# A change to a kernel

A Trainium2 kernel in raw Bass. Each change is traced through the code before it is run; then its result is given, and at the end why.

## The inputs

From the reference program:

~~~python
D_MODEL = 2048
BATCH = 1
SEQ = 256
DEPTH = 1
N_MEM = 256
NORM_EPS = 1e-6
SSD_WIDTH = D_MODEL // 2
SSD_HEAD_DIM = 64
SSD_HEADS = SSD_WIDTH // SSD_HEAD_DIM
SSD_GROUPS = 2
SSD_HEADS_PER_GROUP = SSD_HEADS // SSD_GROUPS
SSD_STATE = 128
SSD_CONV = 4
SSD_CHUNK = 128
SSD_CONV_DIM = SSD_WIDTH + 2 * SSD_GROUPS * SSD_STATE
SSD_IN = SSD_WIDTH + SSD_CONV_DIM + SSD_HEADS
RWKV_WIDTH = D_MODEL - SSD_WIDTH
RWKV_HEAD_DIM = 64
RWKV_HEADS = RWKV_WIDTH // RWKV_HEAD_DIM
RWKV_DECAY_RANK = 96
RWKV_AAA_RANK = 96
RWKV_GATE_RANK = 256
RWKV_IN = 3 * RWKV_WIDTH + RWKV_DECAY_RANK + RWKV_AAA_RANK + RWKV_GATE_RANK
RWKV_LN_EPS = 64e-5
MIX_WIDTH = SSD_WIDTH + RWKV_WIDTH
D_IN = SSD_IN + RWKV_IN
XATTN_HEADS = 4
XATTN_HEAD_DIM = D_MODEL // XATTN_HEADS
D_FF = 4 * D_MODEL
GRID_W = 64
CTX_LEN = 256
D_MIX = D_MODEL
HEAD_DIM = 128
NA_WIDTH = D_MIX // 2
NA_HEADS = NA_WIDTH // HEAD_DIM
NA_KH = 8
NA_KW = 16
FN_WIDTH = D_MIX // 4
FN_GROUPS = 4
HY_ORDER = 2
HY_BANDS = 16
def setup_inputs(seed=0):
    out = dict(first_inputs(seed))
    for name, value in second_inputs(seed + 1).items():
        if name != "x":
            out[name + "_2"] = value
    return out
def setup_inputs(seed=0):
    import zlib
    import numpy as np
    out = dict(_drawn_inputs(seed))
    spreads = {}
    factors = {'norm_mix_g': 2.709,
     'ssd_conv_b': 6.753,
     'ssd_norm_g': 4.999,
     'rwkv_w2': 7.308,
     'rwkv_a0': 4.184,
     'rwkv_k_k': 4.581,
     'rwkv_k_a': 3.123,
     'rwkv_ln_w': 8.0,
     'rwkv_ln_b': 8.0,
     'norm_x_g': 8.0,
     'norm_mem_g': 8.0,
     'norm_ffn_g': 3.398,
     'final_norm_g': 2.852,
     'norm1_g_2': 8.0,
     'norm2_g_2': 21.844,
     'na_rpb_2': 64.0,
     'hy_conv_b_2': 40.078,
     'hy_b1_2': 7.274,
     'hy_b2_2': 8.0,
     'hy_freq_2': 8.0,
     'hy_bias_2': 8.0,
     'mix_norm_g_2': 35.392,
     'ffn_conv_b_2': 24.304,
     'final_norm_g_2': 20.679}
    for name, (base, spread) in spreads.items():
        noise = np.random.default_rng([zlib.crc32(name.encode()), seed]).standard_normal(out[name].shape)
        drawn = base * np.exp(spread * noise) if base else spread * noise
        out[name] = jnp.asarray(drawn.astype(out[name].dtype))
    for name, factor in factors.items():
        out[name] = (out[name] * factor).astype(out[name].dtype)
    return out
~~~

## The kernel

This version passes the check below. Parts that the changes do not touch are left out, as marked.

~~~python
from contextlib import ExitStack
from itertools import accumulate, islice
import concourse.bass as bass
from concourse import mybir
F32 = mybir.dt.float32
F32R = mybir.dt.float32r
ACT = mybir.ActivationFunctionType
ALU = mybir.AluOpType
AX_X = mybir.AxisListType.X
ADD, SUB, MUL, MAX, MIN = ALU.add, ALU.subtract, ALU.mult, ALU.max, ALU.min
P = 128
T = 256
# ... lines 13 to 28 left out
XSC = 512.0 ** -0.5
NSC = 128.0 ** -0.5
# ... lines 31 to 36 left out
MATS = ["ident", "ones", "bones"]
MATS1 = ["cm", "l1", "t1", "t2", "t4", "t8", "t16", "t32", "strict", "incl"]
def offsets(items):
    out, at = {}, 0
# ... lines 41 to 47 left out
    def up(self, *points):
        self.n += self.by
        for point in points:
            self.points[point] = self.n
        return self.sem, self.by
    def at(self, *point):
        return self.sem, self.points.get(point[0] if len(point) == 1 else point, self.by)
# ... lines 55 to 136 left out
def build(nc, A_, out):
    top = ExitStack()
    with top:
# ... lines 140 to 145 left out
        def scope(side="left"):
            st = ExitStack()
            return st, lambda name, shape, dt=F32: st.enter_context(nc.sbuf_tensor(name, shape, dt, side=side))
        base, new = scope()
        PSUM = top.enter_context(nc.psum_tensor("psum", [P, 8, 512], F32))
# ... lines 151 to 155 left out
        MT = new("mats", [P, len(MATS) * P])
# ... lines 157 to 160 left out
        ident, ones, bones = (MT[:, i * P:(i + 1) * P] for i in range(3))
# ... lines 162 to 191 left out
        HD = new("hd", [64, 3, T])
# ... lines 193 to 205 left out
        ST = new("st", [P, 2, 512])
# ... lines 207 to 241 left out
        TM = new("tm4", [P, 8, T])
# ... lines 243 to 246 left out
        SMX = new("sm4", [P, 8, 4])
        MO4 = TM[:, 2:4, :].rearrange("p a t -> p (a t)")
        s5, new = scope()
        KX = new("kx", [P, 16, T])
        VX = new("vx", [P, 2, 2048])
        QT = new("qt", [P, 16, T])
        PT = TM[:, 4:8, :].rearrange("p (a m) t -> p a m t", a=2)
# ... lines 254 to 264 left out
        K2 = new("k2", [P, 8, 512])
# ... lines 266 to 268 left out
        SM6 = new("sm6", [P, 8, 4])
# ... lines 270 to 277 left out
        QT2 = new("q2", [P, 8, T])
        BI = new("bi", [P, 2, 2, T])
        MS = new("ms", [P, 2, T])
        PP = new("pp", [P, 2, 512])
# ... lines 282 to 290 left out
        AB = K2[:, 0:4, :].rearrange("p a n -> p (a n)").rearrange("p (q g t) -> p q g t", q=2, t=T)
        ZK, Q1 = K2[:, 4:6, :], K2[:, 6:8, :]
# ... lines 293 to 317 left out
        res, xat, ctx, ff1, sn = (Stage(count, n) for n in ("res", "xattn", "ctx", "ffn1", "norm2"))
        inn, nat, hyn, fou, mgd, ff2 = (Stage(count, n) for n in ("inner", "na", "hyena", "fourier", "merged", "ffn2"))
# ... lines 320 to 477 left out
        def gemm_wide_p(e, blocks, X, need, carry=None):
# ... lines 479 to 552 left out
        def ada_first_v(e):
            e.wait_ge(*d_mt.at("all"))
            e.reduce_max(CB[:, :], ident.rearrange("p (c r) -> p r c", r=32)[:, 0:2, :], AX_X).then_inc(*ada.v.up("comb"))
# ... lines 556 to 613 left out
        def norm_a(e, s, src, tmp, rs, n_eps, H, gain=None, shift=None, need=None):
# ... lines 615 to 625 left out
            e.activation(rs, PSUM[:, 4, 0:T], ACT.Sqrt, bias=col("eps6"), scale=1.0 / 2048).then_inc(*s.a.up("rt"))
            yield
            yield from normed_a(e, s, tmp, H, gain, shift)
        def normed_a(e, s, tmp, H, gain, shift):
            for g in range(4):
# ... lines 631 to 635 left out
                if shift:
                    for j in range(4):
                        x = e.activation(t[:, j, :], t[:, j, :], ACT.Identity, bias=shift(4 * g + j), scale=gain(4 * g + j))
# ... lines 639 to 713 left out
        def sums_a(e, s, src, tmp, rs, rc=None, weight=None):
# ... lines 715 to 723 left out
            x = e.activation(rs, PSUM[:, 4, 0:T], ACT.Sqrt, bias=col("eps6"), scale=1.0 / 2048)
            if rc is not None:
                x = e.activation(rc, PSUM[:, 5, 0:4], ACT.Sqrt, bias=col("eps6"), scale=1.0 / 2048)
# ... lines 727 to 753 left out
        def x_high(e, g):
            e.wait_ge(*d_x0[g].at("all"))
            for j in range(4 * g, 4 * g + 4):
                x = e.activation(HH[:, j, :], X0[:, j, :], ACT.Copy, scale=col("norm_mix_g", j))
# ... lines 758 to 765 left out
        def mem_high(e, g):
            e.wait_ge(*mm.at("chunk", PL["in_rwkv"][-1][3][g][0]))
            for j in range(4 * g, 4 * g + 4):
                x = e.activation(HH[:, j, :], MX[:, j, :], ACT.Copy, scale=col("norm_mem_g", j))
# ... lines 770 to 824 left out
        def spectrum_v(e):
            d = [HD[:, i, :] for i in range(3)]
            yield
            for layer, bias in enumerate(("hy_b1", "hy_b2")):
                e.wait_ge(*spt.p.at("layer", layer))
                e.tensor_scalar(d[0], PSUM[0:64, 6 + layer, 0:T], col(bias, rows=64), col("hy_freq", rows=64), ADD,
# ... lines 831 to 992 left out
        def ssd_a(e):
            for n, j in enumerate(CONV):
                e.wait_ge(*ssd.v.at("conv", n))
                e.activation(XB[:, j, 3:T + 3], AC[:, j % 2, :], ACT.Silu, bias=col("conv_b", j)).then_inc(*ssd.a.up(("xs", n)))
                yield
            d = [DT[0:16, i, :] for i in range(4)]
            e.activation(d[2][:, 0:1], col("a_log", rows=16), ACT.Exp)
            e.wait_ge(*ssd.v.at("abs"))
            e.activation(d[1], d[1], ACT.Exp, scale=-1.0).then_inc(*ssd.a.up())
            yield
            e.wait_ge(*ssd.a.now())
            e.activation(d[1], d[1], ACT.Ln, bias=col("one", rows=16)).then_inc(*ssd.a.up("ln"))
# ... lines 1005 to 1011 left out
            for c in range(2):
                if c == 0:
                    e.wait_ge(*ssd.v.at("de"))
                    e.activation(DE[:, 0, :], DE[:, 0, :], ACT.Exp)
                    e.activation(DE[:, 1, :], CST[:, 1, :], ACT.Exp).then_inc(*ssd.a.up("de"))
                for b in range(4, 8):
                    h4 = slice(4 * b - 16, 4 * b - 12)
                    e.wait_ge(*ssd.v.at("neg", c, b))
                    e.activation(E[:, h4, :], E[:, h4, :], ACT.Exp).then_inc(*ssd.a.up(("exp", c, b)))
# ... lines 1021 to 1023 left out
                if c == 0:
                    yield
                    for g in range(2):
                        e.wait_ge(*ssd.p.at("st", g))
                        e.activation(ST[:, g, :], PSUM[:, 4 + g, :], ACT.Copy).then_inc(*ssd.a.up(("st", g)))
# ... lines 1029 to 1034 left out
            for g in range(2):
# ... lines 1036 to 1039 left out
                e.activation(RGS[:, g, :], PSUM[:, 4 + g, 0:T], ACT.Sqrt, bias=col("eps6"), scale=1.0 / 512).then_inc(*ssd.a.up(("rg", g)))
# ... lines 1041 to 1044 left out
        def ssd_p(e):
# ... lines 1046 to 1052 left out
            for c in range(2):
                e.transpose(PSUM[:, 4, 32 * c:32 * c + 16], d[0][:, 128 * c:128 * c + 128], ident[0:16, 0:16])
                x = e.transpose(PSUM[:, 4, 32 * c + 16:32 * c + 32], CSR[:, 128 * c:128 * c + 128], ident[0:16, 0:16])
# ... lines 1056 to 1063 left out
            for g in range(2):
                x = e.transpose(PSUM[:, 6, g * 128:g * 128 + 128], XB[:, 8 + g, 3:131], ident)
# ... lines 1066 to 1068 left out
            for c in range(2):
# ... lines 1070 to 1073 left out
                for j in range(8):
                    x = e.transpose(PSUM[:, 4 + 2 * c + j // 4, (j % 4) * 128:(j % 4) * 128 + 128],
                                    XB[:, j, 3 + 128 * c:131 + 128 * c], ident)
# ... lines 1077 to 1079 left out
            for c in range(2):
# ... lines 1081 to 1093 left out
                if c == 0:
                    yield
                    e.wait_ge(*ssd.v.at("xe"))
                    for g in range(2):
                        e.matmul(PSUM[:, 4 + g, :], BM[:, g, :], XE[:, g * 512:g * 512 + 512], start=True,
                                 stop=True).then_inc(*ssd.p.up(("st", g)))
# ... lines 1100 to 1106 left out
                if c == 1:
                    e.wait_ge(*ssd.a.at("st", 1))
# ... lines 1109 to 1114 left out
            for b in range(4, 8):
                for j in (2 * b - 8, 2 * b - 7):
                    for c in range(2):
                        x = e.transpose(PSUM[:, b, (j % 2) * T + 128 * c:(j % 2) * T + 128 * c + 128],
                                        YK[:, c, 128 * j:128 * j + 128], ident)
# ... lines 1120 to 1163 left out
        def mixing_g(e):
            e.tensor_tensor(M1C[:, 1:10, 0:64], M1C[:, 1:10, 0:64], M1C[:, 1:10, 64:128], ADD).then_inc(*rw.g.up())
            e.tensor_tensor(M1C[:, 0, 0:64], ident[:, 0:64], ident[:, 64:128], ADD).then_inc(*rw.g.up("masks"))
# ... lines 1167 to 1367 left out
        def half_a(e, hf):
# ... lines 1369 to 1371 left out
            for j in range(4):
                x = e.activation(LD[:, j, :], two(4)[:, j, :], ACT.Sigmoid, bias=col("w0", p0 + j))
# ... lines 1374 to 1376 left out
            for j in range(4):
                x = e.activation(IC[:, j, :], two(6)[:, j, :], ACT.Sigmoid, bias=col("a0", p0 + j))
# ... lines 1379 to 1381 left out
            for j in range(4):
                x = e.activation(KK[:, j, :], U(8 + p0 + j), ACT.Copy, scale=col("k_k", p0 + j))
# ... lines 1384 to 1389 left out
            for j in range(4):
                x = e.activation(KM[:, j, :], IC[:, j, :], ACT.Identity, scale=col("k_a", p0 + j), bias=OK[:, p0 + j:p0 + j + 1])
# ... lines 1392 to 1394 left out
            e.activation(LD[:, :, :], LD[:, :, :], ACT.Exp).then_inc(*rw.a.up(("eld", hf)))
            yield 0.5
            e.activation(RT[:, :, :], CC[:, :, :], ACT.Exp).then_inc(*rw.a.up(("rt", hf)))
            e.activation(CC[:, :, :], CC[:, :, :], ACT.Exp, scale=-1.0).then_inc(*rw.a.up(("ec", hf)))
# ... lines 1399 to 1405 left out
            for j in range(4):
                x = e.activation(U(p0 + j), U(p0 + j), ACT.Copy, scale=col("r_k", p0 + j))
# ... lines 1408 to 1418 left out
            e.activation(IC[:, :, :], two(6), ACT.Sqrt, bias=col("eps64"), scale=1.0 / 64).then_inc(*rw.a.up(("sd", hf)))
            e.wait_ge(*rw.v.at("normed", hf))
            for j in range(4):
                x = e.activation(LD[:, j, :], LD[:, j, :], ACT.Identity, scale=col("ln_w", p0 + j), bias=col("ln_b", p0 + j))
# ... lines 1423 to 1537 left out
        def pair_p(e, hf, tq):
# ... lines 1539 to 1542 left out
            def turned(b, src, name):
                for j in range(4):
                    x = e.transpose(PSUM[:, b, 128 * j:128 * j + 128], src[:, j, tsl], ident)
# ... lines 1546 to 1619 left out
            outer(1, [(t.Q, natural, t.MB, slot)], (0, 1) if tq else (1,)).then_inc(*rw.p.up(("ym", *key)))
            yield 0.5
            e.wait_ge(*rw.v.at("ym", *key))
            outer(0, [(t.B, natural, t.W, natural), (t.K, natural, t.V, natural)], (0, 1)).then_inc(*rw.p.up(("c", *key)))
            outer(1, [(t.W, natural, t.MB, slot), (t.V, natural, t.MK, slot)], (0, 1)).then_inc(*rw.p.up(("y1", *key)))
            yield 0.5
        def stage(u):
            return STG[:, u % 4 // 2, T * (u % 2):T * (u % 2) + T]
        def xk_evac_v(e, g, q, t, what):
            e.wait_ge(*mm.at("tile", g, q))
            if t > 3:
                e.wait_ge(*d_stg[t % 4].at("kx", t - 4))
            e.tensor_tensor(stage(t), tile_of(g, q), RS2, MUL).then_inc(*ev_v.up((what, g), ("kx", t)))
        def xk_store_a(e, t):
            e.wait_ge(*ev_v.at("kx", t))
            e.dma_start(KXD[:, t, :], stage(t)).then_inc(*d_stg[t % 4].up(("kx", t)))
        def xv_evac_a(e, g, r, bi, n, what):
            u = 2 * bi + r
            e.wait_ge(*mm.at("tile", g, r))
            e.wait_ge(*(d_stg[u % 4].at("vx", u - 4) if u > 3 else d_stg[u].at("kx", 12 + u)))
            e.activation(stage(u), tok_tile(g, r, n), ACT.Copy, scale=RC2[:, 2 * r:2 * r + 1]).then_inc(*ev_a.up((what, g)))
            e.wait_ge(*ev_a.now())
            e.dma_start(VXD[:, r, n * bi:n * bi + n], stage(u)).then_inc(*d_stg[u % 4].up(("vx", u), "all"))
        def mixed_of(g):
            return YS[:, 4 * g:4 * g + 4, :] if g < 2 else UU(4 * g - 8, 4 * g - 4)
        def mix_a(e, g):
            e.wait_ge(*mm.at("chunk", PL["xv"][-1][3][g][0]))
            if g > 1:
                e.wait_ge(*rw.v.at("out", g - 2))
            e.activation(HH[:, 4 * g:4 * g + 4, :], mixed_of(g), ACT.Copy).then_inc(*mx.a.up(("hi", g)))
        def mix_v(e, g):
            e.wait_ge(*mx.a.at("hi", g))
            e.tensor_tensor(HL[:, 4 * g:4 * g + 4, :], mixed_of(g), HH[:, 4 * g:4 * g + 4, :].bitcast(F32), SUB).then_inc(*mx.v.up(("lo", g)))
        def add_v(e, name, g, q, t, what, scale=None):
            e.wait_ge(*mm.at("tile", g, q))
            for n, half in enumerate((second_of(g, q), first_of(g, q))):
                if n:
                    e.wait_ge(*ev_v.now())
                if scale is None:
                    x = e.tensor_tensor(XT[:, t, :], half, XT[:, t, :], ADD)
                else:
                    x = e.scalar_tensor_tensor(XT[:, t, :], half, scale(t), XT[:, t, :], MUL, ADD)
                x.then_inc(*(ev_v.up((what, g), ("x", name, t)) if n else ev_v.up()))
        def first_part_v(e, g, q, t, what):
            e.wait_ge(*mm.at("tile", g, q))
            e.scalar_tensor_tensor(XT[:, t, :], tile_of(g, q), MOD[:, 32 + t, 0:1], XT[:, t, :], MUL, ADD).then_inc(*ev_v.up((what, g)))
        def squares_a(e, name, t, acc, sq, key, gain=None):
            e.wait_ge(*ev_v.at("x", name, t))
            if t > 2:
                e.wait_ge(*res.g.at(key, name, t - 2))
            e.activation(acc if t == 0 else sq[:, t % 2, :], XT[:, t, :], ACT.Square,
                         scale=1.0 if gain is None else gain(t)).then_inc(*res.a.up((key, name, t)))
        def squares_g(e, name, t, acc, sq, key):
            if t:
                e.wait_ge(*res.a.at(key, name, t))
                if t > 1:
                    e.wait_ge(*res.g.at(key, name, t - 1))
                e.tensor_tensor(acc, acc, sq[:, t % 2, :], ADD).then_inc(*res.g.up((key, name, t)))
        def operand_a(e, name, t, gain):
            e.activation(GH[:, t, :], XT[:, t, :], ACT.Copy, scale=col(gain, t)).then_inc(*res.a.up(("hi", name, t)))
        def operand_v(e, name, t, gain):
            e.wait_ge(*res.a.at("hi", name, t))
            e.scalar_tensor_tensor(GL[:, t, :], XT[:, t, :], col(gain, t), GH[:, t, :].bitcast(F32), MUL,
                                   SUB).then_inc(*res.v.up(("lo", name, t)))
        def next_a(e, name, t, gain):
            squares_a(e, name, t, ACC[:, :], SQ2, "acc")
            operand_a(e, name, t, gain)
        def factor_p(e, name, acc, bank=4, key="acc"):
            e.wait_ge(*res.g.at(key, name, 15))
            e.matmul(PSUM[:, bank, 0:T], ones, acc, start=True, stop=True).then_inc(*res.p.up(("ss", key, name)))
        def factor_a(e, name, rs):
            e.wait_ge(*res.p.at("ss", "acc", name))
            e.activation(rs, PSUM[:, 4, 0:T], ACT.Sqrt, bias=col("eps6"), scale=1.0 / 2048).then_inc(*res.a.up(("rt", name)))
        def factor_v(e, name, rs):
            e.wait_ge(*res.a.at("rt", name))
            e.reciprocal(rs, rs).then_inc(*res.v.up(("rs", name)))
        def xhead_p(e, hd):
            for st in range(2):
                u = 2 * hd + st
                e.wait_ge(*ev_v.at("q", 4 * hd + 3))
# ... lines 1700 to 1717 stand in the diff
                dt = 4 * hd + d
                e.wait_ge(*xat.a.at("ptc", 2 * hd + 1))
                if dt > 1:
                    e.wait_ge(*xat.v.at("o", dt - 2))
                for m in range(2):
                    x = e.matmul(PSUM[:, 6 + d % 2, 0:T], VX[:, m, 128 * dt:128 * dt + 128], PT[:, hd % 2, m, :], start=m == 0, stop=m == 1)
                x.then_inc(*xat.p.up(("pv", dt)))
                yield
        def xhead_v(e, hd):
            for st in range(2):
# ... lines 1728 to 1742 stand in the diff
                e.wait_ge(*xat.a.at("oh", dt))
                e.tensor_tensor(HL[:, dt, :], PSUM[:, 6 + d % 2, 0:T], HH[:, dt, :].bitcast(F32), SUB).then_inc(*xat.v.up(("o", dt)))
                yield
        def xhead_a(e, hd):
            if hd == 0:
                product_done(e, "out")
            for st in range(2):
                u = 2 * hd + st
                s = SMX[:, u % 8, :]
# ... lines 1752 to 1765 stand in the diff
                e.wait_ge(*xat.p.at("pv", dt))
                e.activation(HH[:, dt, :], PSUM[:, 6 + d % 2, 0:T], ACT.Copy).then_inc(*xat.a.up(("oh", dt)))
                yield
        def q_evac_v(e, g, q, t, what):
            e.wait_ge(*ev_a.at("q", t))
            e.tensor_tensor(QT[:, t, :], first_of(g, q), QT[:, t, :], ADD).then_inc(*ev_v.up((what, g)))
            if t == 0:
                e.wait_ge(*res.v.at("rs", "out"))
            e.wait_ge(*ev_v.now())
            e.tensor_tensor(QT[:, t, :], QT[:, t, :], RS[:, 0, :], MUL).then_inc(*ev_v.up(("q", t)))
        def q_evac_a(e, g, q, t, what):
            e.wait_ge(*mm.at("tile", g, q))
            e.activation(QT[:, t, :], second_of(g, q), ACT.Copy).then_inc(*ev_a.up(("q", t)))
        def up_evac_v(e, i, g, q, t, what):
            r = RB[:, t % 4, :]
            e.wait_ge(*ev_a.at("up", i, t))
            e.tensor_tensor(r, first_of(g, q), r, ADD).then_inc(*ev_v.up((what, g)))
            if i == 0 and t == 0:
                e.wait_ge(*res.v.at("rs", "xo"))
            e.wait_ge(*ev_v.now())
            e.scalar_tensor_tensor(r, r, 0.0, RS[:, 0, :], MAX, MUL).then_inc(*ev_v.up(("up", i, t)))
        def up_evac_a(e, i, g, q, t, what):
            e.wait_ge(*mm.at("tile", g, q))
            if i == 0 and t == 0:
                xat.ended(e)
            if t > 3:
                e.wait_ge(*ff1.v.at("lo", i, t - 4))
            elif i:
                e.wait_ge(*ff1.v.at("lo", i - 1, 12 + t))
            e.activation(RB[:, t % 4, :], second_of(g, q), ACT.Copy).then_inc(*ev_a.up(("up", i, t)))
        def up_post_a(e, i, t):
            r = RB[:, t % 4, :]
            if t == 0:
                product_done(e, f"dn{i - 1}" if i else "xo")
            e.wait_ge(*ev_v.at("up", i, t))
            e.activation(r, r, ACT.Square).then_inc(*ff1.a.up())
            e.wait_ge(*ff1.a.now())
            e.activation(HH[:, t, :], r, ACT.Copy).then_inc(*ff1.a.up(("hi", i, t)))
        def up_post_v(e, i, t):
            e.wait_ge(*ff1.a.at("hi", i, t))
            e.tensor_tensor(HL[:, t, :], RB[:, t % 4, :], HH[:, t, :].bitcast(F32), SUB).then_inc(*ff1.v.up(("lo", i, t)))
        def both_squares_a(e, t):
            squares_a(e, "dn3", t, ACC[:, :], SQ2, "acc")
            squares_a(e, "dn3", t, AC2[:, :], TM, "acc2", lambda t: col("final_g", t))
        def both_squares_g(e, t):
            squares_g(e, "dn3", t, ACC[:, :], SQ2, "acc")
            squares_g(e, "dn3", t, AC2[:, :], TM, "acc2")
        def mod_gain(e, n, gain, m, c):
            e.wait_ge(*ada.v.at("mod", (m + 15) // 4))
            return e.scalar_tensor_tensor(GS[:, n, :], MOD[:, m:m + 16, c], 1.0, cols_of(gain, 0, 16), ADD, MUL)
        def ctx_gains_v(e):
            mod_gain(e, 0, "norm1_g", 16, 1).then_inc(*ctx.v.up())
            mod_gain(e, 1, "norm1_g", 16, 0).then_inc(*ctx.v.up())
            e.wait_ge(*ctx.v.now())
            e.tensor_tensor(GS[:, 1, :], GS[:, 1, :], cols_of("final_g", 0, 16), MUL).then_inc(*ctx.v.up("gains"))
            e.wait_ge(*ctx.v.now())
        def inner_a(e):
            xa, xb = SQ2[:, 0, :], SQ2[:, 1, :]
            yield from idle(2)
            factor_a(e, "dn3", RS[:, 0, :])
            yield
            e.wait_ge(*inn.v.at("xa"))
            e.activation(xb, xa, ACT.Sqrt, bias=col("eps6"), scale=1.0 / 2048).then_inc(*inn.a.up("xb"))
            yield
            yield from normed_a(e, inn, TM, GH, lambda j: GS[:, 1, j:j + 1], lambda j: MOD[:, j, 0:1])
            for _ in range(4):
                yield
        def inner_v(e):
            rx, xa, xb = RS[:, 0, :], SQ2[:, 0, :], SQ2[:, 1, :]
            yield from idle(2)
            factor_v(e, "dn3", rx)
            yield
            e.wait_ge(*res.v.now())
            e.tensor_tensor(xa, rx, rx, MUL).then_inc(*inn.v.up())
            e.wait_ge(*inn.v.now())
            e.wait_ge(*res.p.at("ss", "acc2", "dn3"))
            e.tensor_tensor(xa, xa, PSUM[:, 5, 0:T], MUL).then_inc(*inn.v.up("xa"))
            e.wait_ge(*inn.a.at("xb"))
            e.reciprocal(xb, xb).then_inc(*inn.v.up())
            e.wait_ge(*inn.v.now())
            e.tensor_tensor(RS[:, 1, :], xb, rx, MUL).then_inc(*inn.v.up())
            e.wait_ge(*inn.v.now())
            product_done(e, "up3")
            yield
            yield from normed_v(e, inn, XT, TM, RS[:, 1, :], GH, GL, None, True)
            for j in range(16):
                x = e.scalar_tensor_tensor(XT[:, j, :], XT[:, j, :], col("final_g", j), rx, MUL, MUL)
                if j % 4 == 3:
                    x.then_inc(*inn.v.up(("x", j // 4)))
                    yield
        def k2_evac_a(e, half, g, q, t, what):
            e.wait_ge(*mm.at("tile", g, q))
            e.activation(K2[:, t, T * half:T * half + T], tile_of(g, q), ACT.Copy).then_inc(*ev_a.up((what, g), ("k2", half)))
        def v2_evac_a(e, half, g, r, bi, n, what):
            e.wait_ge(*mm.at("tile", g, r))
            e.activation(V2[:, 2 * half + r, n * bi:n * bi + n], tok_tile(g, r, n), ACT.Copy).then_inc(*ev_a.up((what, g), ("v2", half)))
        def q2_evac_a(e, g, q, t, what):
            e.wait_ge(*mm.at("tile", g, q))
            e.activation(QT2[:, t, :], tile_of(g, q), ACT.Copy).then_inc(*ev_a.up((what, g), ("q2", t)))
        def fh_evac_a(e, g, q, t, what):
            e.wait_ge(*mm.at("tile", g, q))
            if t == 4:
                e.wait_ge(*fills.at("hpad"))
            e.activation(FT[:, t, :] if t < 4 else HY[:, t - 4, 1:T + 1], tile_of(g, q), ACT.Copy).then_inc(*ev_a.up((what, g), ("fh", t)))
        def na_g(e, h):
            if h == 0:
                product_done(e, "v2x")
                e.dma_start(MS[:, :, :].rearrange("p a t -> p (a t)"), A_["namask"]).then_inc(*d_ms.up("all"))
            if h > 1:
                e.wait_ge(*nat.v.at("s", 2 * (h - 2) + 1))
            e.dma_start(BI[:, h % 2, :, :], A_["bias"][h].rearrange("(a p) t -> p a t", p=P)).then_inc(*d_bi[h % 2].up(("head", h)))
            if h == 0:
                e.wait_ge(*d_ms.at("all"))
            e.wait_ge(*d_bi[h % 2].at("head", h))
# ... lines 1880 to 1899 stand in the diff
                    e.wait_ge(*nat.a.at("ptc", u - 1))
                for k in range(4):
# ... lines 1902 to 1907 stand in the diff
            for k in range(4):
                x = e.matmul(PSUM[:, 6, 0:T], V2[:, k, 128 * h:128 * h + 128], PT2[:, h % 2, k, :], start=k == 0, stop=k == 3)
            x.then_inc(*nat.p.up(("pv", h)))
# ... lines 1911 to 1954 stand in the diff
        def load_spec(e, o):
            e.dma_start(SPEC[:, :, :, :].rearrange("p b c n -> p (b c n)"), SPD[:, 2048 * o:2048 * o + 2048]).then_inc(*d_sp.up(("order", o)))
        def fourier_p(e):
            for g in range(4):
                if g == 0:
                    e.wait_ge(*d_fc.at("all"))
                    e.wait_ge(*ev_a.at("fh", 15))
                if g > 1:
                    e.wait_ge(*fou.a.at("ab", g - 2))
                for tq in range(2):
                    x = e.matmul(PSUM[:, 1 + 2 * (g % 2), T * tq:T * tq + T], FT[:, g, 128 * tq:128 * tq + 128], FC[:, 1024:1280],
                                 start=True, stop=True)
                x.then_inc(*fou.p.up(("ab", g)))
                yield
            for g in range(4):
                if g == 0:
                    e.wait_ge(*fou.a.at("ab", 3))
                if g > 1:
                    e.wait_ge(*fou.a.at("y", g - 2))
                for n in range(4):
                    k, cs = n // 2, n % 2
                    x = e.matmul(PSUM[:, 1 + 2 * (g % 2), 0:T], AB[:, k, g, 128 * cs:128 * cs + 128],
                                 FC[:, 512 * cs + T * k:512 * cs + T * k + T], start=n == 0, stop=n == 3)
                x.then_inc(*fou.p.up(("y", g)))
                yield
        def fourier_a(e):
            for g in range(4):
                e.wait_ge(*fou.p.at("ab", g))
                e.activation(AB[:, :, g, :], PSUM[:, 1 + 2 * (g % 2), :].rearrange("p (q t) -> p q t", q=2), ACT.Copy).then_inc(*fou.a.up(("ab", g)))
                yield
            for g in range(4):
                e.wait_ge(*fou.p.at("y", g))
                e.activation(Y2[:, 8 + g, :], PSUM[:, 1 + 2 * (g % 2), 0:T], ACT.Copy).then_inc(*fou.a.up(("y", g)))
                yield
        def group_a(e, a_, b_, n, bank):
            for k in range(a_, b_, 4):
                if k == 0:
                    e.wait_ge(*nat.a.at("y", 7))
                elif k == 8:
                    e.wait_ge(*fou.a.at("y", 3))
                elif k == 12:
                    e.wait_ge(*hyn.v.at("out", 1, 3))
                if k:
                    e.wait_ge(*mgd.p.at("ss", k - 4))
                e.activation(TMX[:, :, :], Y2[:, k:k + 4, :], ACT.Square).then_inc(*mgd.a.up(("sq", k)))
                yield
            e.wait_ge(*mgd.p.at("ss", b_ - 4))
            if a_:
                e.wait_ge(*mgd.v.at("scaled", a_ - 4))
            e.activation(RG[:, :], PSUM[:, bank, 0:T], ACT.Sqrt, bias=col("eps6"), scale=1.0 / n).then_inc(*mgd.a.up(("rt", a_)))
            yield
        def group_p(e, a_, b_, n, bank):
            for k in range(a_, b_, 4):
                yield
                e.wait_ge(*mgd.a.at("sq", k))
                for j in range(4):
                    x = e.matmul(PSUM[:, bank, 0:T], ones, TMX[:, j, :], start=k == a_ and j == 0, stop=k + j == b_ - 1)
                x.then_inc(*mgd.p.up(("ss", k)))
            yield
        def group_v(e, a_, b_, n, bank):
            for k in range(a_, b_, 4):
                yield
            e.wait_ge(*mgd.a.at("rt", a_))
            e.reciprocal(RG[:, :], RG[:, :]).then_inc(*mgd.v.up())
            e.wait_ge(*mgd.v.now())
            for k in range(a_, b_, 4):
                for j in range(k, k + 4):
                    x = e.scalar_tensor_tensor(Y2[:, j, :], Y2[:, j, :], col("mix_g", j), RG[:, :], MUL, MUL)
                x.then_inc(*mgd.v.up(("scaled", k)))
            yield
        def merged_high(e, k):
            if k < 8:
                e.wait_ge(*mm.at("chunk", PL["fh"][-1][3][k // 2 + 1][0]))
            e.wait_ge(*mgd.v.at("scaled", k))
            e.activation(GH[:, k:k + 4, :], Y2[:, k:k + 4, :], ACT.Copy).then_inc(*mgd.a.up(("hi", k)))
        def merged_low(e, k):
            e.wait_ge(*mgd.a.at("hi", k))
            e.tensor_tensor(GL[:, k:k + 4, :], Y2[:, k:k + 4, :], GH[:, k:k + 4, :].bitcast(F32), SUB).then_inc(*mgd.v.up(("lo", k)))
        def conv_v(e, a_, b_):
            for j in range(a_, b_):
# ... lines 2035 to 2043 left out
        def conv_a(e, a_, b_):
            for j in range(a_, b_):
                e.wait_ge(*hyn.v.at("conv", j))
                e.activation(HY[:, j, 1:T + 1], CA[:, j % 2, :], ACT.Identity, bias=col("hy_cb", j)).then_inc(*hyn.a.up(("conv", j)))
# ... lines 2048 to 2098 left out
        def hyena_p(e):
            yield from idle(4)
            for o in range(2):
# ... lines 2102 to 2105 left out
                for tq in range(2):
                    for j in range(4):
                        x = e.transpose(PSUM[:, 4 + tq, 128 * j:128 * j + 128], HY[:, j, 1 + 128 * tq:129 + 128 * tq], ident)
# ... lines 2109 to 2170 left out
        def gate_post_a(e, i, t):
# ... lines 2172 to 2175 left out
            e.activation(GA[:, t, :], CV[:, t % 2, :], ACT.Gelu_apprx_tanh, bias=col("ff_cb", gt)).then_inc(*ff2.a.up(("gelu", gt)))
# ... lines 2177 to 2215 left out
        def tensor(e):
# ... lines 2217 to 2243 left out
            side.beside(gemm_wide_p(e, PL["xo"][0:2], HX, lambda e, k: e.wait_ge(*xat.v.at("o", 4 * (k // 4) + 3))), 2.0)
# ... lines 2245 to 2247 left out
            side = Side(idle(6), norm_p(e, ctx, TM, lambda e: e.wait_ge(*res.a.at("rt", "xo"))))
            extra = ada_p(e, "ada2", MO4, WA)
            for i in range(4):
                if i == 1:
                    xat.ended(e)
# ... lines 2253 to 2287 left out
            nat.ended(e)
# ... lines 2289 to 2306 left out
        def vector(e):
# ... lines 2308 to 2359 left out
            side = Side(idle(6), norm_v(e, ctx, CX, TM, RS[:, 1, :], CH, CL, lambda j: GS[:, 0, j:j + 1],
# ... lines 2361 to 2396 left out
            nat.ended(e)
# ... lines 2398 to 2425 left out
        def scalar(e):
# ... lines 2427 to 2476 left out
            side = Side(idle(6), norm_a(e, ctx, CX, TM, RS[:, 1, :], "eps6", CH, lambda j: GS[:, 0, j:j + 1],
# ... lines 2478 to 2521 left out
            nat.ended(e)
# ... lines 2523 to 2549 left out
        def gpsimd(e):
# ... lines 2551 to 2575 left out
            e.dma_start(KX[:, :, :], KXD).then_inc(*d_kx.up())
# ... lines 2577 to 2581 left out
            xat.ended(e)
            e.dma_start(CX[:, :, :], A_["ctx"]).then_inc(*d_cx.up("all"))
            for _ in norm_g(e, ctx, TM):
# ... lines 2585 to 2593 left out
            nat.ended(e)
# ... lines 2595 to 2628 left out
def _layout(inp):
# ... lines 2630 to 2703 left out
    st = np.clip(cc - 8, 0, 48)
    inside = (cc[None, :] >= st[:, None]) & (cc[None, :] < st[:, None] + 16)
    dr = row[None, :] - row[:, None] + 7
    dc = np.clip(cc[None, :] - cc[:, None] + 15, 0, 30)
    d["bias"] = np.ascontiguousarray(a["na_rpb_2"][0][:, dr, dc])
# ... lines 2709 to 2727 left out
~~~

## The check

Each version is built for the chip and then run in the instruction-level simulator with its race detector on. The run must end, and the outputs must be finite and agree with the reference within bounds. A version can fail by a data race, a semaphore race, a deadlock, NaN or inf, wrong values, a read of memory that it has not written, or a refusal by the build. The simulator fills memory that was never written with NaN and refuses most reads of bytes that still belong to an earlier tile. The race detector takes semaphore waits and drains, with what follows from them, as order. Queue order serves between TensorE's matmuls and transposes, except in the row-tile case below; on another engine it does not order a compute instruction's write after an earlier compute instruction's read, whatever the distance. It also counts as data races, when nothing orders them, two engines on one PSUM bank and 32-partition quadrant, reads included; two matmuls from different row tiles of one tiling mode into one bank and quadrant; and two Pool instructions in which different Q7 cores both read or both write the same 16 partitions, the cores being counted from each operand's start partition. A wait on an engine's compute instruction covers its earlier compute instructions. Most reads of SBUF or PSUM bytes last written under another tensor's name are refused, padding included.

## Change 1, to the kernel above

~~~diff
--- before.py
+++ after.py
@@ -1700,18 +1700,21 @@
                 if u == 0:
                     e.wait_ge(*d_kx.at("all"))
                     e.wait_ge(*res.a.at("rt", "out"))
-                else:
-                    e.wait_ge(*xat.a.at("e", u - 1))
+                if u > 1:
+                    e.wait_ge(*xat.a.at("e", u - 2))
                 for k in range(4):
-                    x = e.matmul(PSUM[:, 4, 0:T], QT[:, 4 * hd + k, 128 * st:128 * st + 128], KX[:, 4 * hd + k, :], start=k == 0, stop=k == 3)
+                    x = e.matmul(PSUM[:, 4, T * st:T * st + T], QT[:, 4 * hd + k, 128 * st:128 * st + 128], KX[:, 4 * hd + k, :],
+                                 start=k == 0, stop=k == 3)
                 x.then_inc(*xat.p.up(("qk", u)))
                 yield
+            for st in range(2):
+                u = 2 * hd + st
                 p = TM[:, u % 4, :]
                 e.wait_ge(*xat.v.at("p", u))
-                if u:
-                    e.wait_ge(*xat.a.at("ptc", u - 1))
+                if u > 1:
+                    e.wait_ge(*xat.a.at("ptc", u - 2))
                 for m in range(2):
-                    x = e.transpose(PSUM[:, 5, 128 * m:128 * m + 128], p[:, 128 * m:128 * m + 128], ident)
+                    x = e.transpose(PSUM[:, 5, T * st + 128 * m:T * st + 128 * m + 128], p[:, 128 * m:128 * m + 128], ident)
                 x.then_inc(*xat.p.up(("pt", u)))
                 yield
             for d in range(4):
@@ -1728,15 +1731,18 @@
                 u = 2 * hd + st
                 s = SMX[:, u % 8, :]
                 e.wait_ge(*xat.p.at("qk", u))
-                e.reduce_max(s[:, 0:1], PSUM[:, 4, 0:T], AX_X).then_inc(*xat.v.up())
+                e.reduce_max(s[:, 0:1], PSUM[:, 4, T * st:T * st + T], AX_X).then_inc(*xat.v.up())
                 e.wait_ge(*xat.v.now())
                 e.tensor_scalar(s[:, 1:2], s[:, 0:1], -XSC, None, MUL).then_inc(*xat.v.up(("m", u)))
+                yield
+            for st in range(2):
+                u = 2 * hd + st
+                s = SMX[:, u % 8, :]
                 e.wait_ge(*xat.a.at("e", u))
                 e.reciprocal(s[:, 3:4], s[:, 2:3]).then_inc(*xat.v.up())
                 e.wait_ge(*xat.v.now())
                 p = TM[:, u % 4, :]
                 e.tensor_scalar(p, p, s[:, 3:4], None, MUL).then_inc(*xat.v.up(("p", u)))
-                yield
                 yield
             for d in range(4):
                 dt = 4 * hd + d
@@ -1752,14 +1758,16 @@
                 e.wait_ge(*xat.v.at("m", u))
                 if u > 3:
                     e.wait_ge(*xat.p.at("pt", u - 4))
-                e.activation(TM[:, u % 4, :], PSUM[:, 4, 0:T], ACT.Exp, bias=s[:, 1:2], scale=XSC,
+                e.activation(TM[:, u % 4, :], PSUM[:, 4, T * st:T * st + T], ACT.Exp, bias=s[:, 1:2], scale=XSC,
                              accum_out=s[:, 2:3]).then_inc(*xat.a.up(("e", u)))
                 yield
+            for st in range(2):
+                u = 2 * hd + st
                 e.wait_ge(*xat.p.at("pt", u))
                 if hd > 1:
                     e.wait_ge(*xat.p.at("pv", 4 * (hd - 2) + 3))
-                e.activation(PT[:, hd % 2, :, 128 * st:128 * st + 128], PSUM[:, 5, 0:256].rearrange("p (m s) -> p m s", m=2),
-                             ACT.Copy).then_inc(*xat.a.up(("ptc", u)))
+                e.activation(PT[:, hd % 2, :, 128 * st:128 * st + 128],
+                             PSUM[:, 5, T * st:T * st + T].rearrange("p (m s) -> p m s", m=2), ACT.Copy).then_inc(*xat.a.up(("ptc", u)))
                 yield
             for d in range(4):
                 dt = 4 * hd + d
@@ -1880,20 +1888,23 @@
             e.tensor_tensor(BI[:, h % 2, :, :], BI[:, h % 2, :, :], MS[:, :, :], ADD).then_inc(*nat.g.up(("bias", h)))
             for _ in range(8):
                 yield
+        def score_bank(u):
+            return PSUM[:, 4 + 3 * (u % 2), :]
         def na_p(e, h):
             yield
-            for qt in range(2):
-                u = 2 * h + qt
+            for u in (2 * h, 2 * h + 1):
+                qt = u % 2
                 if u == 0:
                     e.wait_ge(*ev_a.at("v2", 1))
                     e.wait_ge(*ev_a.at("k2", 0))
                     e.wait_ge(*ev_a.at("v2", 0))
-                else:
-                    e.wait_ge(*nat.v.at("s", u - 1))
+                if u > 1:
+                    e.wait_ge(*nat.v.at("s", u - 2))
                 e.wait_ge(*ev_a.at("q2", h))
-                e.matmul(PSUM[:, 4, :], QT2[:, h, 128 * qt:128 * qt + 128], K2[:, h, :], start=True, stop=True).then_inc(*nat.p.up(("qk", u)))
-                yield
-                yield
+                e.matmul(score_bank(u), QT2[:, h, 128 * qt:128 * qt + 128], K2[:, h, :], start=True, stop=True).then_inc(*nat.p.up(("qk", u)))
+                yield
+            yield
+            for u in (2 * h, 2 * h + 1):
                 p = PP[:, u % 2, :]
                 e.wait_ge(*nat.v.at("p", u))
                 if u:
@@ -1902,6 +1913,7 @@
                     x = e.transpose(PSUM[:, 5, 128 * k:128 * k + 128], p[:, 128 * k:128 * k + 128], ident)
                 x.then_inc(*nat.p.up(("pt", u)))
                 yield
+            yield
             e.wait_ge(*nat.a.at("ptc", 2 * h + 1))
             if h:
                 e.wait_ge(*nat.a.at("y", h - 1))
@@ -1911,44 +1923,49 @@
             yield
         def na_v(e, h):
             yield
-            for qt in range(2):
-                u = 2 * h + qt
+            for u in (2 * h, 2 * h + 1):
                 p = PP[:, u % 2, :]
                 s = SM6[:, u % 8, :]
                 e.wait_ge(*nat.p.at("qk", u))
                 if u > 1:
                     e.wait_ge(*nat.p.at("pt", u - 2))
-                e.tensor_scalar(p[:, T:512], PSUM[:, 4, T:512], NSC, None, MUL)
+                e.tensor_scalar(p[:, T:512], score_bank(u)[:, T:512], NSC, None, MUL)
                 e.wait_ge(*nat.g.at("bias", h))
-                e.scalar_tensor_tensor(p[:, 0:T], PSUM[:, 4, 0:T], NSC, BI[:, h % 2, qt, :], MUL, ADD).then_inc(*nat.v.up(("s", u)))
+                e.scalar_tensor_tensor(p[:, 0:T], score_bank(u)[:, 0:T], NSC, BI[:, h % 2, u % 2, :], MUL, ADD).then_inc(*nat.v.up(("s", u)))
                 e.wait_ge(*nat.v.now())
                 e.reduce_max(s[:, 0:1], p, AX_X).then_inc(*nat.v.up())
                 e.wait_ge(*nat.v.now())
                 e.tensor_scalar(s[:, 1:2], s[:, 0:1], -1.0, None, MUL).then_inc(*nat.v.up(("m", u)))
                 yield
+            yield
+            for u in (2 * h, 2 * h + 1):
+                p = PP[:, u % 2, :]
+                s = SM6[:, u % 8, :]
                 e.wait_ge(*nat.a.at("e", u))
                 e.reciprocal(s[:, 3:4], s[:, 2:3]).then_inc(*nat.v.up())
                 e.wait_ge(*nat.v.now())
                 e.tensor_scalar(p, p, s[:, 3:4], None, MUL).then_inc(*nat.v.up(("p", u)))
                 yield
-                yield
+            yield
             yield
         def na_a(e, h):
             yield
-            for qt in range(2):
-                u = 2 * h + qt
+            for u in (2 * h, 2 * h + 1):
                 p = PP[:, u % 2, :]
                 s = SM6[:, u % 8, :]
                 e.wait_ge(*nat.v.at("m", u))
                 e.activation(p, p, ACT.Exp, bias=s[:, 1:2], accum_out=s[:, 2:3]).then_inc(*nat.a.up(("e", u)))
                 yield
-                yield
+            yield
+            for u in (2 * h, 2 * h + 1):
+                qt = u % 2
                 e.wait_ge(*nat.p.at("pt", u))
                 if h > 1:
                     e.wait_ge(*nat.p.at("pv", h - 2))
                 e.activation(PT2[:, h % 2, :, 128 * qt:128 * qt + 128], PSUM[:, 5, :].rearrange("p (k s) -> p k s", k=4),
                              ACT.Copy).then_inc(*nat.a.up(("ptc", u)))
                 yield
+            yield
             e.wait_ge(*nat.p.at("pv", h))
             e.activation(Y2[:, h, :], PSUM[:, 6, 0:T], ACT.Copy).then_inc(*nat.a.up(("y", h)))
             yield
~~~

### Trace

1. The diff, hunk by hunk.
 - `xhead_p` scores: the output moves from `PSUM[:, 4, 0:T]` to `PSUM[:, 4, T * st:T * st + T]`. The wait on `xat.a` "e" goes from u-1 to u-2. The loop closes and a second `st` loop opens.
 - `xhead_p` transposes: bank 5 columns `T * st + 128 * m`. The "ptc" wait goes from u-1 to u-2.
 - `xhead_v`: `reduce_max` reads the `st` half of bank 4. The loop is split, with "m" first and "p" second.
 - `xhead_a`: `Exp` reads the `st` half of bank 4. The loop is split, and the copy to `PT` reads the `st` half of bank 5.
 - `na_p`: new `score_bank(u)` gives bank 4 or 7. The "s" wait goes from u-1 to u-2, and the loops are split.
 - `na_v`, `na_a`: loops split, score reads through `score_bank(u)`, yields moved.

2. Shapes and operands of the attention hunk. T is 256, so st=0 takes fp32 columns 0..255 and st=1 takes 256..511. Both lie in one 2 KiB bank of 512 fp32, so no matmul leaves bank 4 and no transpose leaves bank 5 (the highest column is 256+128+128=512). `PSUM[:, 5, T * st:T * st + T].rearrange("p (m s) -> p m s", m=2)` splits 256 into 2x128 and matches the `PT` slice. The operands are legal.

3. Does the second group's `start=True` spoil the first group's scores? Group u=0 runs k=0..3 and closes with `stop=k == 3` before group u=1 starts, as both are on one queue. The Trainium skill's PSUM page says that a first matmul clears the written bits of the whole bank but not the data. Group 0 has no further matmul to add, so its sums stay. The values are safe on this count.

4. Signals in the attention hunk, head 0. PE: qk0, qk1, then pt0 (waits p0), pt1 (waits p1), then pv (waits ptc 1). Vector: m0 (waits qk0), m1 (waits qk1), p0 (waits e0), p1 (waits e1). Scalar: e0 (waits m0), e1 (waits m1), ptc0 (waits pt0), ptc1 (waits pt1). Each wait names something earlier in this order, so no cycle appears. Head 1: qk2 waits e0 and qk3 waits e1, both already issued; e4 in head 2 waits pt0. Yields in the two `st` loops total four on each of the three engines, as before. No deadlock here.

5. Who holds bank 4 at the first trip? Question: can PE write the upper half of bank 4 while Vector reads the lower half?
 - PE issues qk0, ending with `x.then_inc(*xat.p.up(("qk", u)))`, then reaches u=1. `if u > 1:` is false, so no wait on "e" stands. The four matmuls write `PSUM[:, 4, 256:512]`, all 128 partitions.
 - Vector has `e.wait_ge(*xat.p.at("qk", u))` with u=0, then `e.reduce_max(s[:, 0:1], PSUM[:, 4, T * st:T * st + T], AX_X)` reads columns 0..255 of bank 4, all partitions.
 - qk0 precedes both, and no wait in either direction links qk1 with this read. Kept in the split loop, the removed `else: e.wait_ge(*xat.a.at("e", u - 1))` would have held qk1 until `Exp` of u=0, itself behind `reduce_max` through "m", had finished; before the change PE also waited for "p" 0 ahead of qk1, and the split takes that away.
 - The columns are disjoint, but the check counts two engines on one bank and quadrant. The PSUM page likewise guards by bank and quadrant, not address, and reports errors for disjoint columns of one bank. All four quadrants are shared here. This is an unordered pair on every schedule.

6. Could a generator's `yield` between the two score groups order them? `yield` only shares out the emission of instructions on one queue; the printed attention body adds no semaphore wait at it. Interleaved work could carry its own waits in unprinted lines, but none is shown that names this `reduce_max`, "m" 0 or "e" 0. The finding of step 5 stands on the printed lines.

7. Scalar against Vector in the same bank. `Exp` of u=0 waits "m" 0 and reads `PSUM[:, 4, 0:256]`. `reduce_max` of u=1 waits only "qk" 1 and reads `PSUM[:, 4, 256:512]`; Vector's wait on "e" 0 now sits in the second loop, after it. The old order had that wait before the next `reduce_max`. Two engines read bank 4 unordered, which the check counts as well, reads included. `Exp` of u=0 may also meet qk1.

8. A middle trip, head 1, u=2: PE waits `xat.a.at("e", 0)` and writes bank 4 columns 0..255. The `Exp` of u=1 reads columns 256..511. Yet pv of head 0 waits "ptc" 1, which lies after "e" 1 on Scalar, and PE issues pv before qk2, so that pair is ordered. The within-head pair qk3 against `reduce_max` of u=2 repeats step 5: of the `xat` signals, qk3 waits only for "e" 1. It recurs in each of the four heads, the last being u=6 and u=7.

9. Bank 5: pt1 needs "p" 1 and has no "ptc" wait, as u=1. The Scalar copy of u=0 waits only "pt" 0 and reads columns 0..255. pt1 writes 256..511 with "p" 1 possibly already met, since Vector's p1 depends on e1, which precedes ptc0 on Scalar. A third unordered bank pair.

10. `na_p` and its partners. `score_bank(0)` is bank 4 and `score_bank(1)` is bank 7, so qk1 does not share a bank with Vector's reads of u=0. qk2 waits "s" 0, whose wait covers the earlier `tensor_scalar` on Vector. Bank 5 keeps `e.wait_ge(*nat.a.at("ptc", u - 1))`. `PP` slot u%2 is rewritten only after "pt" u-2. Order: qk0, qk1, s/m 0 and 1, e 0 and 1, p, pt0, ptc0, pt1, ptc1, pv; no cycle. Whether unprinted work beside it uses bank 7 cannot be seen. This part alternates banks where the attention part only halves one.

11. Weighing. Values, signals and shapes hold. The first fault met is bank 4 in head 0: the qk1 matmuls against the `reduce_max` of u=0, unordered on every schedule and in all four quadrants. The bank 4 read pair and the bank 5 pair follow it. The forecast is a data race by PSUM bank conflict.

Verdict before the run: it fails with a data race (chance of passing: 3 in 100).

### Result

The version failed with a data race.

~~~text
PsumBankConflict: PSUM bank conflict (core 0): DVE READ(psum) and the earlier PE WRITE(psum) both use PSUM bank 4, partitions 0-31, and nothing orders them: the earlier instruction is PE instruction #6825 and engine DVE is only synchronized with PE instructions through #6821.
Prior Instruction I-9728 :  PE Matmult out=[dt.float32@psum_set+2304:[[4096, 128], [1, 256]]] in=[dt.float32@kx_set+768:[[4096, 128], [1, 256]], dt.float32@qt_set+896:[[4096, 128], [1, 128]]] start_tensor_calc=False stop_tensor_calc=True tile_size=(128, 128) tile_position=(0, 0)  update:S[s_xattn_pe]++1
Current Instruction I-25728 : DVE TensorReduce wait:S[s_xattn_pe]>=1 out=[dt.float32@sm4_set:[[32, 128], [1, 1]]] in=[dt.float32@psum_set+2048:[[4096, 128], [1, 256]]] op=AluOpType.max axis=AxisListType.X  update:S[s_xattn_dve]++1
~~~

## Trying a fix

Step 5 found it: PE #6825 writes psum_set+2304 (bank 4, column 256, qk 1), while the DVE reduce_max of u=0 reads from psum_set+2048, knowing PE through #6821. Steps 7 and 9 name its siblings. Each `st` needs its own bank, 4 or 5, shared by scores and transposes.

~~~diff
--- before.py
+++ after.py
@@ -1704,5 +1704,5 @@
                     e.wait_ge(*xat.a.at("e", u - 2))
                 for k in range(4):
-                    x = e.matmul(PSUM[:, 4, T * st:T * st + T], QT[:, 4 * hd + k, 128 * st:128 * st + 128], KX[:, 4 * hd + k, :],
+                    x = e.matmul(PSUM[:, 4 + st, 0:T], QT[:, 4 * hd + k, 128 * st:128 * st + 128], KX[:, 4 * hd + k, :],
                                  start=k == 0, stop=k == 3)
                 x.then_inc(*xat.p.up(("qk", u)))
@@ -1715,5 +1715,5 @@
                     e.wait_ge(*xat.a.at("ptc", u - 2))
                 for m in range(2):
-                    x = e.transpose(PSUM[:, 5, T * st + 128 * m:T * st + 128 * m + 128], p[:, 128 * m:128 * m + 128], ident)
+                    x = e.transpose(PSUM[:, 4 + st, 128 * m:128 * m + 128], p[:, 128 * m:128 * m + 128], ident)
                 x.then_inc(*xat.p.up(("pt", u)))
                 yield
@@ -1732,5 +1732,5 @@
                 s = SMX[:, u % 8, :]
                 e.wait_ge(*xat.p.at("qk", u))
-                e.reduce_max(s[:, 0:1], PSUM[:, 4, T * st:T * st + T], AX_X).then_inc(*xat.v.up())
+                e.reduce_max(s[:, 0:1], PSUM[:, 4 + st, 0:T], AX_X).then_inc(*xat.v.up())
                 e.wait_ge(*xat.v.now())
                 e.tensor_scalar(s[:, 1:2], s[:, 0:1], -XSC, None, MUL).then_inc(*xat.v.up(("m", u)))
@@ -1759,5 +1759,5 @@
                 if u > 3:
                     e.wait_ge(*xat.p.at("pt", u - 4))
-                e.activation(TM[:, u % 4, :], PSUM[:, 4, T * st:T * st + T], ACT.Exp, bias=s[:, 1:2], scale=XSC,
+                e.activation(TM[:, u % 4, :], PSUM[:, 4 + st, 0:T], ACT.Exp, bias=s[:, 1:2], scale=XSC,
                              accum_out=s[:, 2:3]).then_inc(*xat.a.up(("e", u)))
                 yield
@@ -1768,5 +1768,5 @@
                     e.wait_ge(*xat.p.at("pv", 4 * (hd - 2) + 3))
                 e.activation(PT[:, hd % 2, :, 128 * st:128 * st + 128],
-                             PSUM[:, 5, T * st:T * st + T].rearrange("p (m s) -> p m s", m=2), ACT.Copy).then_inc(*xat.a.up(("ptc", u)))
+                             PSUM[:, 4 + st, 0:T].rearrange("p (m s) -> p m s", m=2), ACT.Copy).then_inc(*xat.a.up(("ptc", u)))
                 yield
             for d in range(4):
~~~

Within a bank the chain is qk, reduce_max, Exp, "p", transpose, "ptc", each behind a wait; the next head's qk follows the pv wait on "ptc" 2*hd+1. No signal count or space changes. Bank 5 is now written earlier in head 0, behind "q" and "rt" waits that likely cover its old readers. The remaining risk is the first use of bank 7 by `na_p`, beside unprinted work. Chance of passing: 86 in 100.

The patched version passed the check.

The pass confirms that the patch cures the fault: `4 + st` separates u=0 from u=1 for scores and copies, and both overlaps stay. No wait is added. The forecast's cover for bank 5's earlier readers rested on left-out lines; the run found no conflict there, nor in bank 7. No hunk was tested alone, and the patched version was not run on a chip. Restoring the u-1 waits would also order these pairs, at the price of the overlap.

## Why change 1 failed

The rule comes from the check: two engines on one PSUM bank and quadrant need an order, whatever the columns. The Trainium skill's PSUM page agrees. Before the change, PE reached each later score group only behind its wait on "p" u-1, and the `else:` wait on "e" u-1 asked for the previous `Exp` as well; either put the group behind that `Exp` and its `reduce_max`, and the split loop with the relaxed wait dropped both.

A chip would be harmed whenever the two overlap in time: the skill page measured matmul writes against VectorE reads, even at disjoint columns, as `PSUM_COLLISION`, with the colliding reads returning mostly wrong data.

The trace in hindsight. The verdict before the run was right, and step 5 decided it. Recounted: `256+128+128=512`, four yields per engine, and u=6 with u=7 as the last pair all hold.

Steps 7 and 9 named further unordered pairs, in bank 4 and in bank 5, which the message does not reach. The patched version has none of them, because u=0 and u=1 no longer share a bank. From one head to the next it rests on what step 8 used: pv waits for "ptc" 2*hd+1 and PE issues it before the next scores. That now matters for the copies as well, since the relaxed "e" u-2 wait alone would not cover them.

Step 6 left unprinted side work open; the message confirms that nothing orders the pair. Step 10 left other users of bank 7 open; the patched version keeps those score lines unchanged and passes, which settles it for the simulator.

To carry over. When a change double-buffers PSUM by taking two halves of one bank and relaxes a wait from u-1 to u-2, check bank and quadrant rather than columns: every cross-engine pair that the dropped wait ordered needs another order, another bank or disjoint quadrants.
